# A change to a kernel

A Trainium2 kernel in Tile. Each change is traced through the code before it is run; then its result is given, and at the end why.

## The inputs

From the reference program:

~~~python
D_MODEL = 1024
BATCH = 1
SEQ = 256
DEPTH = 1
HEAD_DIM = 64
N_HEADS_A = 8
WIDTH_A = N_HEADS_A * HEAD_DIM
KV_RANK = 128
N_IDX_HEADS = 4
IDX_DIM = 64
INDEX_TOPK = 256
N_HEADS_B = 8
WIDTH_B = N_HEADS_B * HEAD_DIM
Q_BLOCK = 128
N_BUCKETS = 32
MAX_DISTANCE = 128
N_EXPERTS = 32
TOP_K = 4
D_EXPERT = 1024
SWIGLU_LIMIT = 7.0
SWIGLU_ALPHA = 1.702
MOE_BLOCK = 256
LN_EPS = 1e-5
RMS_EPS = 1e-6
DN_ALPHA = (2 * DEPTH) ** 0.25
DN_BETA = (8 * DEPTH) ** -0.25
COL_SPLITS = (WIDTH_A, KV_RANK, N_IDX_HEADS * IDX_DIM, IDX_DIM, N_IDX_HEADS,
              WIDTH_B, WIDTH_B, WIDTH_B, D_MODEL, D_MODEL)
N_COLS = sum(COL_SPLITS)
kernel_name = "hybrid_dsa_stickbreak_moe_deepnorm"
_drawn_inputs = setup_inputs
def setup_inputs(seed: int = 0) -> dict:
    key = jax.random.key(seed)
    ks = jax.random.split(key, 24)
    L, D, E, F = DEPTH, D_MODEL, N_EXPERTS, D_EXPERT
    def nrm(k, shape, s):
        return jax.random.normal(k, shape, jnp.float32) * s
    col_scale = jnp.concatenate([
        jnp.ones((sum(COL_SPLITS[:7]),), jnp.float32),
        jnp.full((WIDTH_B,), DN_BETA, jnp.float32),
        jnp.ones((2 * D,), jnp.float32)])
    return {
        "x": nrm(ks[0], (BATCH, SEQ, D), 1.0),
        "c": nrm(ks[1], (BATCH, D), 1.0),
        "rel_bias": nrm(ks[2], (N_BUCKETS, N_HEADS_A), 0.5),
        "w_ada": nrm(ks[3], (L, D, 6 * D), 0.5 * D ** -0.5),
        "b_ada": nrm(ks[4], (L, 6 * D), 0.01),
        "w_in": nrm(ks[5], (L, D, N_COLS), D ** -0.5) * col_scale,
        "g_kv": 1.0 + nrm(ks[6], (L, KV_RANK), 0.02),
        "w_uk": nrm(ks[7], (L, KV_RANK, N_HEADS_A, HEAD_DIM), KV_RANK ** -0.5),
        "w_uv": nrm(ks[8], (L, KV_RANK, N_HEADS_A, HEAD_DIM), KV_RANK ** -0.5 * DN_BETA),
        "w_a_out": nrm(ks[9], (L, WIDTH_A, D), WIDTH_A ** -0.5 * DN_BETA),
        "w_b_out": nrm(ks[10], (L, WIDTH_B, D), WIDTH_B ** -0.5 * DN_BETA),
        "w_o": nrm(ks[11], (L, D, D), D ** -0.5 * DN_BETA),
        "ln1_g": 1.0 + nrm(ks[12], (L, D), 0.02),
        "ln1_b": nrm(ks[13], (L, D), 0.01),
        "w_router": nrm(ks[14], (L, D, E), D ** -0.5),
        "b_router": nrm(ks[15], (L, E), 0.01),
        "w_gu": nrm(ks[16], (L, E, D, 2 * F), D ** -0.5),
        "b_gu": nrm(ks[17], (L, E, 2 * F), 0.01),
        "w_dn": nrm(ks[18], (L, E, F, D), F ** -0.5 * DN_BETA),
        "b_dn": nrm(ks[19], (L, E, D), 0.01),
        "ln2_g": 1.0 + nrm(ks[20], (L, D), 0.02),
        "ln2_b": nrm(ks[21], (L, D), 0.01),
    }
def setup_inputs(seed=0):
    import zlib
    import numpy as np
    out = dict(_drawn_inputs(seed))
    spreads = {}
    factors = {'rel_bias': 8.0,
     'b_ada': 8.0,
     'g_kv': 8.0,
     'w_uk': 6.267,
     'w_uv': 4.103,
     'w_a_out': 4.181,
     'ln1_g': 22.683,
     'ln1_b': 42.523,
     'b_router': 200.0,
     'b_gu': 200.0,
     'b_dn': 200.0,
     'ln2_g': 26.686,
     'ln2_b': 48.755,
     'w_b_out': 8.0,
     'w_router': 3.055,
     'w_gu': 4.088,
     'w_dn': 3.631}
    for name, (base, spread) in spreads.items():
        noise = np.random.default_rng([zlib.crc32(name.encode()), seed]).standard_normal(out[name].shape)
        drawn = base * np.exp(spread * noise) if base else spread * noise
        out[name] = __import__('jax').numpy.asarray(drawn.astype(out[name].dtype))
    for name, factor in factors.items():
        out[name] = (out[name] * factor).astype(out[name].dtype)
    return out
~~~

## The kernel

This version passes the check below. Parts that the changes do not touch are left out, as marked.

~~~python
import math
from contextlib import ExitStack
import numpy as np
import concourse.bass as bass
import concourse.tile as tile
from concourse import mybir
from concourse._compat import with_exitstack
F32 = mybir.dt.float32
F32R = mybir.dt.float32r
BF16 = mybir.dt.bfloat16
I32 = mybir.dt.int32
AF = mybir.ActivationFunctionType
ALU = mybir.AluOpType
AX = mybir.AxisListType
S = 256
D = 1024
HA = 8
HB = 8
R = 128
NIDX = 4
TOPK = 64
E = 32
F = 1024
STATIC = 2
NBIG = 6
NMID = 8
NB = 32
ALPHA = 2.0 ** 0.25
LN_EPS = 1e-5
RMS_EPS = 1e-6
NEG = -1.0e30
GONE = -3.0e38
LIMIT = 7.0
SW = 1.702
SILU_MAX = float(np.float32(SW * LIMIT / (1.0 + math.exp(-SW * LIMIT))))
def bucket_onehot():
    n = np.maximum(np.arange(384) - 127, 0)
    nf = np.maximum(n, 1).astype(np.float32)
    large = 16 + (np.log(nf / np.float32(16)) / np.float32(math.log(8.0)) * np.float32(16)).astype(np.int32)
    b = np.where(n < 16, n, np.minimum(large, NB - 1))
    return (b[None, :] == np.arange(NB)[:, None]).astype(np.float32)
class Rot:
    def __init__(self, pool, ids):
        self.pool, self.ids, self.n = pool, ids, 0
    def tile(self, shape, dt, name, tag=None):
        self.n += 1
        return self.pool.tile(shape, dt, name=name, tag=self.ids[(self.n - 1) % len(self.ids)])
@with_exitstack
def trunk_kernel(ctx: ExitStack, tc: tile.TileContext, i, out):
    nc = tc.nc
    PSUM = bass.MemoryType.PSUM
# ... lines 52 to 55 left out
    const = ctx.enter_context(tc.tile_pool(name="const", bufs=1))
    keep = ctx.enter_context(tc.tile_pool(name="keep", bufs=1))
    wring = ctx.enter_context(tc.tile_pool(name="wring", bufs=1))
    dram = ctx.enter_context(tc.tile_pool(name="dram", bufs=1, space=bass.MemoryType.DRAM))
    ident = const.tile([128, 128], F32, name="ident")
    flip = const.tile([128, 128], F32, name="flip")
    before = const.tile([128, 128], F32, name="before")
    ones = const.tile([128, 128], F32, name="ones")
    iota = const.tile([128, 256], F32, name="iota")
    tok = const.tile([128, 2], F32, name="tok")
    sel = const.tile([128, 32], F32R, name="sel")
    nc.vector.memset(ones, 1.0)
    nc.gpsimd.affine_select(ident, ones, [[-1, 128]], ALU.is_equal, 0.0, base=0, channel_multiplier=1)
    nc.gpsimd.affine_select(flip, ones, [[1, 128]], ALU.is_equal, 0.0, base=-127, channel_multiplier=1)
    nc.gpsimd.affine_select(before, ones, [[1, 128]], ALU.is_gt, 0.0, base=0, channel_multiplier=-1)
    nc.gpsimd.iota(iota, [[1, 256]], base=1, channel_multiplier=0, allow_small_or_imprecise_dtypes=True)
    nc.gpsimd.iota(tok, [[128, 2]], base=1, channel_multiplier=1, allow_small_or_imprecise_dtypes=True)
    sel4 = [const.tile([128, 32], F32, name=f"sel4{q}") for q in range(4)]
# ... lines 74 to 79 left out
    kadd = const.tile([128, E], F32, name="kadd")
    ecol = const.tile([E, 1], F32, name="ecol")
# ... lines 82 to 85 left out
    eps_ln = const.tile([128, 1], F32, name="eps_ln")
    eps_rms = const.tile([128, 1], F32, name="eps_rms")
    nc.gpsimd.memset(eps_ln, LN_EPS)
    nc.gpsimd.memset(eps_rms, RMS_EPS)
    x = keep.tile([128, 2, D], F32, name="x")
    modrow = dram.tile([4, D], F32, name="modrow")
    def row_load(dst, src, n):
        nc.sync.dma_start(dst, bass.AP(tensor=src.tensor, offset=src.offset, ap=[[0, 128], [1, n]]))
    def bcast_load(pool, src, n, name, tag=None):
        t = pool.tile([128, n], F32, name=name, tag=tag or name)
        row_load(t, src, n)
        return t
    stat_ins = []
    def layer_stats(sp, src, tag):
        st = sp.tile([128, 2, 6], F32, name="st_" + tag, tag="st", bufs=4)
        for a in range(2):
            stat_ins.append(nc.vector.bn_stats(st[:, a, :], src[:, a * 512:(a + 1) * 512]))
            if tag[0] == "x":
                tc.keep_in_program_order(stat_ins[-1])
        return finish_stats(sp, st, tag)
    def finish_stats(sp, st, tag, late=False):
        mv = sp.tile([128, 2], F32, name="mv_" + tag, tag="mv", bufs=4)
        ins = nc.vector.bn_aggr(mv, st)
        rs = sp.tile([128, 1], F32, name="rs_" + tag, tag="rs", bufs=4)
        sq = nc.scalar.activation(rs, mv[:, 1:2], AF.Sqrt, bias=eps_ln)
        if tag[0] == "x":
            tc.keep_in_program_order(ins)
            tc.keep_in_program_order(sq)
        elif not late:
            nc.vector.reciprocal(rs, rs)
        return mv, rs
    def norm_affine(dst, src, mv, rs, g, b, tmp):
        nc.vector.scalar_tensor_tensor(tmp, src, mv[:, 0:1], g, op0=ALU.subtract, op1=ALU.mult)
        nc.vector.scalar_tensor_tensor(dst, tmp, rs, b, op0=ALU.mult, op1=ALU.add)
    def norm_affine_side(sp, dst, src, mv, rs, g, b, *cols):
        shift = sp.tile([128, 1], F32, name="shift", tag="nm")
        nc.gpsimd.tensor_scalar(shift, mv[:, 0:1], rs, -1.0, op0=ALU.mult, op1=ALU.mult)
        for c in cols:
            nc.scalar.activation(dst[:, c], src[:, c], AF.Identity, scale=rs, bias=shift)
            nc.gpsimd.tensor_mul(dst[:, c], dst[:, c], g[:, c])
            nc.gpsimd.tensor_add(dst[:, c], dst[:, c], b[:, c])
    NRING = 3
    ring = Rot(wring, [f"w{q}" for q in range(NRING)])
    feed = {"loads": [], "issued": 0, "retired": 0, "tiles": {}}
    WH = wring.tile([128, 4, 1024], F32R, name="WH", tag="w3")
    WL = wring.tile([128, 4, 1024], F32R, name="WL", tag="w4")
    def queue_load(key, src, shape, n=None, pieces=1):
        feed["loads"].append((key, src, shape, n, pieces))
    def pump(ahead=NRING):
        while feed["issued"] < len(feed["loads"]) and feed["issued"] - feed["retired"] < ahead:
            key, src, shape, n, pieces = feed["loads"][feed["issued"]]
            w = ring.tile(shape, F32, name="w")
            step = shape[1] // pieces
            for k in range(0, shape[1], step):
                nc.sync.dma_start(w[:, k:k + step, :n] if n else w[:, k:k + step], src[:, k:k + step])
            feed["tiles"][key] = w
            feed["issued"] += 1
    def retire(key):
        del feed["tiles"][key]
        feed["retired"] += 1
        pump()
# ... lines 147 to 191 left out
    LA = 3
    sp = ctx.enter_context(tc.tile_pool(name="sp", bufs=1))
    wk = ctx.enter_context(tc.tile_pool(name="wk", bufs=2))
    banks = ctx.enter_context(tc.tile_pool(name="banks", bufs=1, space=PSUM))
    big = Rot(sp, ("g0", "g1", "g2"))
    pj, mm, tp = Rot(banks, ("b0", "b1", "b2")), Rot(banks, ("b3", "b4", "b5")), Rot(banks, ("b6", "b7"))
    c8 = sp.tile([8, 128], F32, name="c8", tag="vb")
    nc.sync.dma_start(c8, i["c"].rearrange("o (k p) -> (o k) p", p=128))
    b12 = sp.tile([12, 512], F32, name="b12", tag="obL")
    nc.sync.dma_start(b12, i["b_ada"].rearrange("o (k p) -> (o k) p", p=512))
    pump(1)
    for tt in range(2):
        nc.sync.dma_start(x[:, tt, :], i["x"][0, tt * 128:(tt + 1) * 128, :])
    pump()
    psc = tp.tile([128, 8], F32, name="psc", tag="tp")
    nc.tensor.transpose(psc, c8, ident[:8, :8])
    csig = sp.tile([128, 8], F32, name="csig")
    nc.scalar.activation(csig, psc, AF.Sigmoid)
    cs = sp.tile([128, 8], F32, name="cs")
    nc.vector.tensor_mul(cs, csig, psc)
    def pin(ins, j=0):
        if j < 4:
            tc.keep_in_program_order(ins)
    def ada_acc(j, step):
        w = feed["tiles"]["ada", j]
        a = wk.tile([128, 512], F32, name="ada", tag="ada")
        pin(nc.vector.tensor_scalar(a, w[:, 0, :], cs[:, 0:1], None, op0=ALU.mult), j)
        for k in range(1, 8):
            pin(nc.vector.scalar_tensor_tensor(a, w[:, k, :], cs[:, k:k + 1], a, op0=ALU.mult, op1=ALU.add), j)
            if k % step == step - 1 and k < 7:
                yield
        retire(("ada", j))
        return a
    psb = tp.tile([128, 4, 12], F32, name="psb", tag="tp")
    for q in range(4):
        nc.tensor.transpose(psb[:, q, :], b12[:, q * 128:(q + 1) * 128], ident[:12, :12])
    bcol = sp.tile([128, 4, 12], F32, name="bcol")
    nc.scalar.copy(bcol[:, :, 0:2], psb[:, :, 0:2])
    nc.scalar.activation(bcol[:, :, 2:4], psb[:, :, 2:4], AF.Copy, bias=1.0)
    def ada_cols(j, mid=()):
        w = feed["tiles"]["ada", j]
        a = wk.tile([128, 512], F32, name="ada", tag="ada")
        pscol[j] = banks.tile([128, 4], F32, name="psa", tag=f"b{j}" if j < 3 else "b6")
# ... lines 235 to 247 left out
    def ada_fin(j, g, dst):
        q = slice(2 * (g % 2), 2 * (g % 2) + 2)
        d = dst[:, 2 * g:2 * g + 2]
        tc.keep_in_program_order(nc.scalar.copy(d, pscol[j][:, q]))
        nc.gpsimd.tensor_add(d, d, bcol[:, q, j])
    pscol = {}
    def ada_rows(j, row, plus, step):
        a = yield from ada_acc(j, step)
        yield
        ps = tp.tile([128, 512], F32, name="psr", tag="tp")
        nc.tensor.matmul(ps, ones, a, start=True, stop=False)
        nc.tensor.matmul(ps, sel[:64, j:j + 1].to_broadcast([64, 128]), b2, start=False, stop=True)
        r = a[0:1, :]
        nc.scalar.activation(r, ps[0:1, :], AF.Copy, bias=plus)
        q = j % 2
        nc.gpsimd.dma_start(modrow[row:row + 1, q * 512:(q + 1) * 512], r)
    sh1 = sp.tile([128, 8], F32, name="sh1")
    sc1 = sp.tile([128, 8], F32, name="sc1")
    hH = sp.tile([128, 8, S], F32R, name="hH")
    hL = sp.tile([128, 8, S], F32R, name="hL")
    xns = sp.tile([128, 2, D], F32, name="xns", tag="gaT")
    def modulated(g):
        ada_fin(g // 2, g, sh1)
        ada_fin(2 + g // 2, g, sc1)
        pt = mm.tile([128, 2, S], F32, name="pt", tag="tp")
# ... lines 273 to 276 left out
        hf = wk.tile([128, 2, S], F32, name="hf", tag="rl")
# ... lines 278 to 284 left out
    def low_part(g):
        ks = slice(2 * g, 2 * g + 2)
        pin(nc.vector.tensor_sub(hL[:, ks, :], hfs[g], hH[:, ks, :].bitcast(F32)))
    hfs = {}
    def run(g):
        for _ in g:
            pass
    xst = []
    ada_cols(0)
    for tt in range(2):
        xst.append(layer_stats(wk, x[:, tt, :], f"x{tt}"))
    ada_cols(2)
    for tt in range(2):
# ... lines 298 to 309 left out
    rel = sp.tile([NB, HA], F32, name="rel")
    nc.sync.dma_start(rel, i["rel_bias"])
    oneh = sp.tile([NB, 384], F32, name="oneh", tag="kdup")
    nc.sync.dma_start(oneh, i["bucket"])
    wuk = sp.tile([128, 512], F32, name="wuk", tag="qiT")
    nc.sync.dma_start(wuk, i["w_uk"][0].rearrange("r h d -> r (h d)"))
    wuv = sp.tile([128, 512], F32, name="wuv")
    nc.sync.dma_start(wuv, i["w_uv"][0].rearrange("r h d -> r (h d)"))
    gkv = bcast_load(sp, i["g_kv"], R, "gkv")
    b2f = big.tile([64, 512], F32, name="b2f")
    b2 = sp.tile([64, 512], F32R, name="b2")
# ... lines 321 to 323 left out
    psf = tp.tile([HA, 384], F32, name="psf", tag="tp")
    nc.tensor.matmul(psf, rel, oneh, start=True, stop=True)
    fb = sp.tile([HA, 384], F32, name="fb", tag="g1")
    nc.scalar.copy(fb, psf)
    fd = dram.tile([HA, 384], F32, name="fd")
    nc.gpsimd.dma_start(fd, fb)
    biasT = sp.tile([128, HA, S], F32, name="biasT")
    nc.gpsimd.dma_start(biasT, bass.AP(tensor=fd.tensor, offset=fd.offset, ap=[[1, 128], [384, HA], [1, S]]))
    wukT = sp.tile([128, 4, 128], F32, name="wukT")
    pt = tp.tile([128, 4, 128], F32, name="pt", tag="tp")
# ... lines 334 to 339 left out
    def mult_T(n, evac):
        name, kp = units[n]
        if kp == 0:
            pend[name] = [pj.tile([128, 2, S], F32, name=f"psp{a}", tag="pj") for a in range(2)]
# ... lines 344 to 356 left out
    def mult_N(n, evac):
        name, kp = units[n]
        if kp == 0:
            pend[name] = [pj.tile([128, 512], F32, name=f"psn{a}", tag="pj") for a in range(2)]
# ... lines 361 to 373 left out
    kv = sp.tile([128, 2, 452], F32, name="kv")
    kdup = sp.tile([128, 2, 2, 64], F32, name="kdup")
    qaT = sp.tile([128, 4, S], F32, name="qaT")
    qbT = sp.tile([128, 4, S], F32, name="qbT")
    kbT = sp.tile([128, 4, S], F32, name="kbT")
    vb = sp.tile([128, 2, 512], F32, name="vb")
    ckv = sp.tile([128, 2, R], F32, name="ckv")
    ckT = sp.tile([128, S], F32, name="ckT")
    ckR = sp.tile([128, 2, R], F32, name="ckR", tag="sco1")
    qiT = sp.tile([128, 2, S], F32, name="qiT")
    kiT = sp.tile([128, S], F32, name="kiT")
    qlT = sp.tile([128, HA, S], F32, name="qlT")
    obH = sp.tile([128, 4, S], F32R, name="obH")
    obL = sp.tile([128, 4, S], F32R, name="obL")
    late = {}
    def evac_kv(tt, ps):
        nc.scalar.copy(kv[:, tt, :], ps)
        nc.vector.tensor_copy(kdup[:, tt], ps[:, None, 384:448].to_broadcast([128, 2, 64]))
    def evac_gate(which, q):
        def f(a, ps):
            if which not in late:
                late[which] = sp.tile([128, 8, S], F32, name=which + "T", tag="gaT" if which == "ga" else "biasT")
            nc.scalar.activation(late[which][:, 4 * q + 2 * a:4 * q + 2 * a + 2, :], ps, AF.Sigmoid)
        return f
    def to(dst):
        return lambda a, ps: nc.scalar.copy(dst[:, 2 * a:2 * a + 2, :], ps)
# ... lines 400 to 403 left out
    def head_pairs(q, lhs, rhs, n, put):
        pp = [mm.tile([128, 2, S], F32, name=f"psh{a}", tag="mm") for a in range(2)]
        for b in range(2):
            for a in range(2):
                hs = slice(a * 64, (a + 1) * 64)
                nc.tensor.matmul(pp[a][:, b, :n], lhs(hs, 2 * q + b), rhs(hs, 2 * q + b), start=True, stop=True)
        for a in range(2):
            put(slice(a, a + 3, 2), pp[a][:, :, :n])
    def rows_T(src, nb):
        pt = tp.tile([128, 4, 128], F32, name="pt", tag="tp")
        for a in range(nb):
            nc.tensor.transpose(pt[:, a, :], src[:, a * 128:(a + 1) * 128], ident)
        pT = wk.tile([128, 2, 128], F32, name="pT", tag="pT", bufs=4)
        nc.scalar.copy(pT[:, :nb, :], pt[:, :nb, :])
        return pT
    madd = []
    def sparse_prepare():
        pts = []
        for tt in range(2):
            pt = tp.tile([128, 4, 128], F32, name="pt", tag="tp")
# ... lines 424 to 429 left out
            ss = wk.tile([128, 1], F32, name="ss", tag="ss")
            sq = wk.tile([128, R], F32, name="sq", tag="ada")
# ... lines 432 to 435 left out
        for tt in range(2):
# ... lines 437 to 439 left out
            sco = sp.tile([128, nk + 8], F32, name=f"sco{tt}")
            nc.gpsimd.memset(sco[:, nk:], NEG)
            pp = [mm.tile([128, 2, S], F32, name=f"psi{a}", tag="mm") for a in range(2)]
# ... lines 443 to 446 left out
            for a in range(2):
                rl = wk.tile([128, 2, S], F32, name="rl", tag="rl")
# ... lines 449 to 459 left out
        for tt in range(2):
            rt = wk.tile([128, 1], F32, name="rt", tag="rt")
# ... lines 462 to 465 left out
        for dst, swap in ((ckT.rearrange("p (a d) -> p a d", a=2), False), (ckR, True)):
            pt = tp.tile([128, 2, 128], F32, name="pt", tag="tp")
# ... lines 468 to 471 left out
        for r in range(TOPK // 8):
            for tt in range(2):
                m8 = wk.tile([128, 8], F32, name="m8", tag="m8", bufs=4)
# ... lines 475 to 478 left out
        for tt in range(2):
            nk = 128 * (tt + 1)
            dg = slice(nk - 128, nk)
            ma = sp.tile([128, nk], F32, name=f"ma{tt}", tag="kdup" if tt else "ma0")
# ... lines 483 to 486 left out
    def absorb():
        for q in range(2):
            head_pairs(q, lambda hs, hp: wukT[hs, hp, :], lambda hs, hp: qaT[hs, hp, :], S,
                       lambda hh, ps: nc.scalar.activation(qlT[:, 4 * q:4 * q + 4][:, hh], ps, AF.Copy,
                                                           scale=64.0 ** -0.5))
            yield
    def sparse(q, tt):
        nk = 128 * (tt + 1)
        ts = slice(tt * 128, (tt + 1) * 128)
        lm = big.tile([128, 4, nk], F32, name="lm")
        mx = wk.tile([128, 4], F32, name="mx", tag="mx")
        sums = wk.tile([128, 4], F32, name="sums", tag="sums")
        back = madd[tt][:, ::-1]
        nc.gpsimd.tensor_add(lm, biasT[:, 4 * q:4 * q + 4, :nk], back[:, None, :].to_broadcast([128, 4, nk]))
        for hp in range(2):
            ps = mm.tile([128, 2, S], F32, name="psl", tag="mm")
# ... lines 503 to 520 left out
        ps = mm.tile([128, 4, 128], F32, name="pso", tag="mm")
# ... lines 522 to 529 left out
    def sparse_out():
        late["oaH"] = sp.tile([128, 4, S], F32R, name="oaH", tag="qaT")
        late["oaL"] = sp.tile([128, 4, S], F32R, name="oaL", tag="kv")
        for hq in range(2):
            ps = mm.tile([128, 2, S], F32, name="psoa", tag="mm")
# ... lines 535 to 544 left out
    for tt in range(2):
        nk = 128 * (tt + 1)
        st = sp.tile([128, 4, nk + 1], BF16, name=f"start{tt}")
# ... lines 548 to 550 left out
    def stick(q, tt):
# ... lines 552 to 555 left out
        fl = big.tile([128, 4, pw], F32, name="fl")
        be = big.tile([128, 4, nk], F32, name="be")
        nc.gpsimd.memset(fl[:, :, nk:], 0.0)
        def put(hh, ps):
            nc.scalar.activation(fl[:, hh, :nk], ps, AF.Sigmoid, scale=-0.125)
            nc.scalar.activation(be[:, hh, :], ps, AF.Sigmoid, scale=0.125)
# ... lines 562 to 575 left out
        ps = mm.tile([128, 2, 128], F32, name="psob", tag="mm")
# ... lines 577 to 589 left out
    def chain(*gs):
        for g in gs:
            yield from g
            yield
    def rows_of(js, step):
        for j in js:
            yield from ada_rows(j, j // 2 - 2, 1.0 if j // 2 == 4 else 0.0, step)
            yield
    at = [(5, sparse_prepare()), (9, absorb()), (8, rows_of((4, 5, 6, 7), 4)), (19, rows_of((8, 9, 10, 11), 3)),
# ... lines 599 to 601 left out
    def advance(n):
        live.extend(g for m, g in at if m == n)
        for g in list(live):
            try:
                next(g)
            except StopIteration:
                live.remove(g)
    conv(2)
    n = 0
    while units[n][0] in cols:
        conv(n + LA)
        name = units[n][0]
        (mult_N if name in ("kv", "vb") else mult_T)(n, evacs[name])
        advance(n)
        n += 1
# ... lines 617 to 620 left out
    l1b = big.tile([128, D], F32, name="l1b")
    row_load(l1b, i["ln1_b"], D)
    wr = sp.tile([128, 8, E], F32, name="wr", tag="ckT")
    nc.sync.dma_start(wr, i["w_router"][0].rearrange("(k p) e -> p k e", p=128))
    br = sp.tile([1, E], F32, name="br")
    nc.sync.dma_start(br, i["b_router"])
    m2 = sp.tile([8, 2, 128], F32, name="m2", tag="sco1")
    nc.sync.dma_start(m2, modrow[1:3, :].rearrange("r (k p) -> k r p", p=128))
    sc2 = big.tile([128, D], F32, name="sc2")
    row_load(sc2, modrow[2:3, :], D)
    sh2 = big.tile([128, D], F32, name="sh2")
    row_load(sh2, modrow[1:2, :], D)
    bdn = sp.tile([E, D], F32, name="bdn", tag="vb")
    nc.sync.dma_start(bdn, i["b_dn"][0])
    pt = tp.tile([128, 2, 8], F32, name="ptm")
    for r in range(2):
        nc.tensor.transpose(pt[:, r, :], m2[:, r, :], ident[:8, :8])
    mc = sp.tile([128, 2, 8], F32, name="mc")
    nc.scalar.copy(mc, pt)
    wm = [sp.tile([128, 8, E], F32, name=f"wm{r}", tag=("ckv", "kiT")[r]) for r in range(2)]
    wsum = sp.tile([128, 2, E], F32, name="wsum", tag="ma0")
    for r in range(2):
        nc.gpsimd.tensor_mul(wm[r], wr, mc[:, r, :, None].to_broadcast([128, 8, E]))
        nc.vector.tensor_reduce(wsum[:, r, :], wm[r].rearrange("p k e -> p e k"), AX.X, ALU.add)
    ps = tp.tile([128, 2, E], F32, name="pss2")
    nc.tensor.matmul(ps, ones, wsum, start=True, stop=False)
    nc.tensor.matmul(ps[:, 0, :], ones[0:1, :], br, start=False, stop=True)
    s2 = sp.tile([128, 2, E], F32, name="s2", tag="sco0")
    nc.scalar.copy(s2[:, 0, :], ps[:, 0, :])
    nc.scalar.mul(s2[:, 1, :], ps[:, 1, :], -1.0)
    gaT, gbT = late["ga"], late["gb"]
    mH = sp.tile([128, 8, S], F32R, name="mH", tag="hH")
    mL = sp.tile([128, 8, S], F32R, name="mL", tag="hL")
    for oH, oL, g, ids in ((late["oaH"], late["oaL"], gaT, (0, 1, 2, 3)), (obH, obL, gbT, (4, 5, 6, 7))):
        pp = [banks.tile([128, 2, S], F32, name=f"psbr{b}", tag=f"b{ids[b]}") for b in range(4)]
        for k in range(4):
            conv(n + LA)
            wh, wl = parts.pop(n)
            for b in range(8):
                bs = slice(b * 128, (b + 1) * 128)
                for m, (l, r) in enumerate(((wh, oH), (wh, oL), (wl, oH))):
                    nc.tensor.matmul(pp[b // 2][:, b % 2, :], l[:, 0, bs], r[:, k, :],
                                     start=(k == 0 and b % 2 == 0 and m == 0), stop=(k == 3 and m == 2),
                                     skip_group_check=True)
            n += 1
        for b in range(4):
            bs = slice(2 * b, 2 * b + 2)
            nc.vector.tensor_mul(g[:, bs, :], g[:, bs, :], pp[b])
            if g is gbT:
                nc.vector.tensor_add(gaT[:, bs, :], gaT[:, bs, :], gbT[:, bs, :])
                nc.scalar.copy(mH[:, bs, :], gaT[:, bs, :])
                nc.vector.tensor_sub(mL[:, bs, :], gaT[:, bs, :], mH[:, bs, :].bitcast(F32))
    bgu = sp.tile([128, 2 * F], F32, name="bgu", tag="biasT")
    nc.gpsimd.memset(bgu, 0.0)
    nc.sync.dma_start(bgu[0:E, :], i["b_gu"][0])
    nc.gpsimd.tensor_scalar_add(bgu[0:E, F:], bgu[0:E, F:], 1.0)
    zz = sp.tile([128, 2, D], F32, name="zz", tag="gaT")
    zst = [wk.tile([128, 2, 6], F32, name=f"zst{tt}", tag="st", bufs=4) for tt in range(2)]
    zbn = {}
    def residual(tt, nh):
        ns = slice(nh * 512, (nh + 1) * 512)
        z = zz[:, tt, ns]
        pin(nc.vector.tensor_mul(z, psy[tt, nh], gate1[:, ns]), 0 if nh else 4)
        pin(nc.vector.scalar_tensor_tensor(z, x[:, tt, ns], ALPHA, z, op0=ALU.mult, op1=ALU.add), 0 if nh else 4)
        zbn[tt, nh] = nc.vector.bn_stats(zst[tt][:, nh, :], z)
    def mult_o(tt, nh, kp):
        wh, wl = parts[n_o + 4 * nh + kp]
        ts = slice(tt * 128, (tt + 1) * 128)
        for q in range(2):
            k = 2 * kp + q
            for m, (l, r) in enumerate(((mH, wh), (mL, wh), (mH, wl))):
                nc.tensor.matmul(psy[tt, nh], l[:, k, ts], r[:, q, :], start=(k == 0 and m == 0),
                                 stop=(k == 7 and m == 2))
    n_o = n
    psy = {(tt, nh): banks.tile([128, 512], F32, name=f"psy{tt}{nh}", tag=f"b{2 * nh + tt}")
# ... lines 696 to 698 left out
        for tt in range(2):
# ... lines 700 to 702 left out
    for tt in range(2):
        residual(tt, 0)
    for tt in range(2):
# ... lines 706 to 710 left out
    xT = sp.tile([128, 8, S], F32, name="xT", tag="qlT")
    posm = sp.tile([128, 2, E], F32, name="posm")
    route = sp.tile([128, 2, E, 2], F32, name="route")
    posr = sp.tile([128, 2, E], F32, name="posr", tag="kiT")
    rouR = sp.tile([128, 2, E, 2], F32, name="rouR")
    gates = sp.tile([128, 2, E], F32, name="gates")
    capb = sp.tile([128, E], F32, name="capb")
    most_i = sp.tile([1, 2], I32, name="most_i")
    who = sp.tile([1, E], I32, name="who", tag="ckT")
    perm = sp.tile([128, E], F32, name="perm", tag="ckv")
    nc.gpsimd.memset(perm, 0.0)
    routed = sp.tile([128, 2, E], F32, name="routed")
    m8s, lgs, anchor = [], [], []
    ln2 = {}
    def normed(tt):
        z = zz[:, tt, :]
        residual(tt, 1)
        pin(zbn[tt, 1])
        mv, rs = finish_stats(wk, zst[tt], f"z{tt}", late=True)
        pin(nc.vector.scalar_tensor_tensor(z, z, mv[:, 0:1], l1g, op0=ALU.subtract, op1=ALU.mult))
        pin(nc.vector.reciprocal(rs, rs))
        pin(nc.vector.scalar_tensor_tensor(x[:, tt, :], z, rs, l1b, op0=ALU.mult, op1=ALU.add))
    def stats2(tt):
        st = wk.tile([128, 2, 6], F32, name=f"st_h{tt}", tag="st", bufs=4)
        for a in range(2):
            pin(nc.vector.bn_stats(st[:, a, :], x[:, tt, a * 512:(a + 1) * 512]))
        ln2[tt] = finish_stats(wk, st, f"h{tt}", late=True)
    def logits(tt):
        ts = slice(tt * 128, (tt + 1) * 128)
        for g in range(2):
            pt = tp.tile([128, 4, 128], F32, name="pt")
# ... lines 742 to 746 left out
        ps = mm.tile([128, E], F32, name="psrt")
# ... lines 748 to 750 left out
    def choose(tt):
        lg = wk.tile([128, E + 8], F32, name="lg", tag="lg")
# ... lines 753 to 757 left out
        m8 = wk.tile([128, 8], F32, name="m8r", tag="m8r")
# ... lines 759 to 761 left out
        lr = wk.tile([128, E + 8], F32, name="lr", tag="lr")
        pin(nc.vector.match_replace(lr, m8, lg, GONE))
        pin(nc.vector.tensor_scalar(routed[:, tt, :], lr[:, :E], -2.0e38, None, op0=ALU.is_lt))
        ps = mm.tile([128, E], F32, name="pspos")
        if tt:
            nc.tensor.matmul(ps, ones, routed[:, 0, :], start=True, stop=False)
        nc.tensor.matmul(ps, before, routed[:, tt, :], start=(tt == 0), stop=True)
        return ps
    def place(tt, ps):
        pin(nc.vector.scalar_tensor_tensor(posm[:, tt, :], ps, 1.0, routed[:, tt, :], op0=ALU.add, op1=ALU.mult))
        for a in range(STATIC):
            ins = nc.vector.tensor_scalar(A0[:, tt, a * 64:(a + 1) * 64], iota[:, :64], posm[:, tt, a:a + 1], None,
                                          op0=ALU.is_equal)
            pin(ins)
        return ins
    A0 = sp.tile([128, 2, 256], F32, name="A", tag="wukT")
    normed(0)
# ... lines 779 to 795 left out
    for tt in range(2):
        nm = wk.tile([128, 1], F32, name="nm", tag="nm")
        nc.gpsimd.tensor_scalar_mul(nm, m8s[tt][:, 0:1], -1.0)
        exs.append(wk.tile([128, E], F32, name="ex", tag="ex"))
        nc.scalar.activation(exs[tt], lgs[tt][:, :E], AF.Exp, bias=nm)
    anchor.append(placed)
    def gate_values():
        for tt in range(2):
            ex = exs[tt]
            nc.vector.tensor_mul(ex, ex, routed[:, tt, :])
            sg = wk.tile([128, 1], F32, name="sg", tag="sg")
            nc.vector.tensor_reduce(sg, ex, AX.X, ALU.add)
            nc.vector.reciprocal(sg, sg)
            nc.vector.tensor_scalar_mul(gates[:, tt, :], ex, sg)
            for r in (route, rouR):
                nc.gpsimd.tensor_copy(r[:, tt, :, 0], tok[:, tt:tt + 1].to_broadcast([128, E]))
            nc.gpsimd.tensor_scalar_mul(route[:, tt, :, 1], gates[:, tt, :], 1.0 / SW)
    def ranks():
        ps = tp.tile([128, 2, E], F32, name="pscnt")
        for tt in range(2):
            nc.tensor.matmul(ps[:, 0, :], ones, routed[:, tt, :], start=(tt == 0), stop=(tt == 1))
        kb = wk.tile([128, E], F32, name="kb", tag="cf", bufs=1)
        nc.vector.scalar_tensor_tensor(kb, ps[:, 0, :], 32.0, kadd, op0=ALU.mult, op1=ALU.add)
        nc.tensor.matmul(ps[:E, 1, 0:1], kb[0:1, :], ones[0:1, 0:1], start=True, stop=True, skip_group_check=True)
        kT = wk.tile([E, 1], F32, name="kT", tag="kT", bufs=1)
        nc.vector.tensor_copy(kT, ps[:E, 1, 0:1])
        ge = wk.tile([E, 2, E], F32, name="ge", tag="ge", bufs=1)
        nc.vector.tensor_scalar(ge[:, 0, :], kb[:E, :], kT, None, op0=ALU.is_ge)
        nc.vector.tensor_scalar(ge[:, 1, :], kb[:E, :], kT, None, op0=ALU.is_le)
        rk = wk.tile([E, 1], F32, name="rk", tag="rk", bufs=1)
        nc.vector.tensor_reduce(rk, ge[:, 0, :], AX.X, ALU.add)
        nc.vector.tensor_scalar(perm[:E, :], iota[:E, :E], rk, None, op0=ALU.is_equal)
        pr = tp.tile([128, 2, E], F32, name="psrank")
        nc.tensor.matmul(pr[0:1, 0, :], ecol, perm[:E, :], start=True, stop=True)
        nc.vector.tensor_copy(who, pr[0:1, 0, :])
        nc.tensor.matmul(pr[:, 1, :], ones[:E, :], ge[:, 1, :], start=True, stop=True, skip_group_check=True)
        c1 = wk.tile([128, 3, E], F32, name="c1", tag="c1", bufs=1)
        for a, (n, v) in enumerate(((STATIC + NBIG + NMID, 32.0), (STATIC + NBIG, 64.0), (STATIC, -64.0))):
            nc.vector.tensor_scalar(c1[:, a, :], pr[:, 1, :], n + 0.5, v, op0=ALU.is_lt, op1=ALU.mult)
        nc.vector.tensor_add(capb, c1[:, 0, :], c1[:, 1, :])
        nc.vector.scalar_tensor_tensor(capb, c1[:, 2, :], 32.0, capb, op0=ALU.add, op1=ALU.add)
        ov = wk.tile([128, E + 1], F32, name="ov", tag="ov", bufs=1)
# ... lines 838 to 841 left out
    def ranked():
        ps = tp.tile([E, 4, 128], F32, name="psT4")
        for a, src in enumerate((posm, gates)):
            for tt in range(2):
                nc.tensor.transpose(ps[:, 2 * a + tt, :], src[:, tt, :], ident)
        pT4 = sp.tile([E, 4, 128], F32, name="pT4", tag="wuv")
        nc.scalar.copy(pT4, ps)
        po = tp.tile([128, 4, E], F32, name="pssort")
        for a in range(4):
            nc.tensor.matmul(po[:, a, :], pT4[:, a, :], perm[:E, :], start=True, stop=True)
        nc.vector.tensor_copy(posr, po[:, 0:2, :])
        nc.vector.tensor_scalar_mul(rouR[:, :, :, 1], po[:, 2:4, :], 1.0 / SW)
        return pT4
    def base_sums(pT4):
        for tt in range(2):
            for nh in range(2):
                ps = tp.tile([128, 512], F32, name="psbd")
                nc.tensor.matmul(ps, pT4[:, 2 + tt, :], bdn[:, nh * 512:(nh + 1) * 512], start=True, stop=True)
                nc.scalar.copy(acc[:, tt, nh * 512:(nh + 1) * 512], ps)
    first = STATIC + NBIG + NMID
    big, mid = list(range(STATIC, STATIC + NBIG)), list(range(STATIC + NBIG, first))
    small = [r for q in range((E - first) // 2) for r in (first + q, E - 1 - q)]
    seq = list(range(STATIC))
    while small:
        seq.append(small.pop(0))
        if big:
            seq.append(big.pop(0))
            seq.append(small.pop(0))
        if mid:
            seq.append(mid.pop(0))
    tiles = [2 if STATIC <= r < STATIC + NBIG else 1 for r in seq]
    places = [32 if r >= first else 64 for r in seq]
    wide = [t * p for t, p in zip(tiles, places)]
    NXR = 5
    xring = Rot(wring, [f"w{q}" for q in range(NXR)])
    xring.n = ring.n
    xfeed = {"list": [], "issued": 0, "retired": 0, "tiles": {}}
    plan = []
# ... lines 880 to 884 left out
    at_unit = {key: n for n, key in enumerate(plan)}
    expert = {}
    def expert_of(j):
        if seq[j] < STATIC:
            return seq[j]
        if j not in expert:
            expert[j] = nc.values_load(who[0:1, seq[j]:seq[j] + 1], engines=[mybir.EngineType.SP],
                                       min_val=0, max_val=E - 1)
        return expert[j]
    def xpump():
        while xfeed["issued"] < len(plan) and xfeed["issued"] - xfeed["retired"] < NXR:
            j, part, u = plan[xfeed["issued"]]
            e = expert_of(j)
            n, src = ((2, w_gu), (4, w_dn))[part]
            w = xring.tile([128, n, 4096 // n], F32, name="wx")
            if isinstance(e, int):
                s = src[:, e, n * u:n * u + n, :]
            else:
                s = src[:, bass.ds(e, 1), n * u:n * u + n, :].rearrange("p o k c -> p (o k) c")
            nc.sync.dma_start(w, s)
            xfeed["tiles"][j, part, u] = w
            xfeed["issued"] += 1
# ... lines 907 to 916 left out
    A, XT, SL, OT, AT, YS, P, PY, ACTV = {0: A0}, {}, {}, {}, {}, {}, {}, {}, {}
    def width(g):
        return sum(wide[j] for j in groups[g])
    def one_hot(g):
        A[g] = sp.tile([128, 2, 256], F32, name="A", tag="qiT" if g % 2 else "wukT")
        for j in groups[g]:
            m = places[j]
            for t in range(tiles[j]):
                c = gof[j][1] + m * t
                for tt in range(2):
                    nc.vector.tensor_scalar(A[g][:, tt, c:c + m], iota[:, m * t:m * t + m],
                                            posr[:, tt, seq[j]:seq[j] + 1], None, op0=ALU.is_equal)
    def gather(g, kp):
        n = width(g)
        if kp == 0:
            XT[g] = sp.tile([128, 8, 256], F32, name="xt", tag="hL" if g % 2 else "qlT")
        ps = ms.tile([128, 2, 256], F32, name="psg")
        for q in range(2):
            k = 2 * kp + q
            for tt in range(2):
                nc.tensor.matmul(ps[:, q, :n], zz[:, tt, k * 128:(k + 1) * 128], A[g][:, tt, :n],
                                 start=(tt == 0), stop=(tt == 1))
        nc.scalar.copy(XT[g][:, 2 * kp:2 * kp + 2, :n], ps[:, :, :n])
    def behind(ins, n):
        if n:
            tc.keep_in_program_order(ins)
    def slots(j):
        g, c = gof[j]
        m = places[j]
        for t in range(tiles[j]):
            ps = ms.tile([128, 2], F32, name="pss")
            n = 0
            for tt in range(2):
                for h in range(128 // m):
                    behind(nc.tensor.matmul(ps[m * h:m * h + m, :], A[g][:, tt, c + m * t:c + m * t + m],
                                            rouR[:, tt, seq[j], :], start=(tt == 0), stop=(tt == 1),
                                            tile_position=(0, m * h)), n)
                    n += 1
            sl = wk.tile([128, 2], F32, name="sl", tag="sl", bufs=4)
            nc.vector.tensor_copy(sl, ps)
            ot = wk.tile([128, S], F32, name="ot", tag="pT", bufs=4)
# ... lines 958 to 960 left out
    def outs(j, t):
        if places[j] == 32:
            return [(P[j, 0, 0], 32 * b, 512 * b) for b in range(4)]
        return [(P[j, t, part], 64 * h, part * F + h * 512) for part in range(2) for h in range(2)]
    def mult_gu(j, u):
        w = xfeed["tiles"].pop((j, 0, u))
        g, c = gof[j]
        m = places[j]
        if u == 0:
            for t in range(tiles[j]):
                b = 2 * parity["gu"]
                parity["gu"] ^= 1
                for part in range(m // 32):
                    P[j, t, part] = banks.tile([128, 512], F32, name="psu", tag=f"b{b + part}")
            hot = ident[:, seq[j]:seq[j] + 1] if seq[j] < STATIC else perm[:, seq[j]:seq[j] + 1]
            for t in range(tiles[j]):
                for n, (ps, p0, c0) in enumerate(outs(j, t)):
# ... lines 978 to 986 left out
    def mult_dn(j, u):
        w = xfeed["tiles"].pop((j, 1, u))
        m = places[j]
        if u == 0:
            for t in range(tiles[j]):
                PY[j, t] = banks.tile([128, 512], F32, name="psd", tag=f"b{4 + parity['dn']}")
# ... lines 993 to 1003 left out
    def act(j):
        n = 2 * places[j]
        for t in range(tiles[j]):
            pa = P.pop((j, t, 0))
            pu = P.pop((j, t, 1)) if n == 128 else pa[64:128, :]
            gm = wk.tile([128, 512], F32, name="gm", tag="rl")
            nc.scalar.activation(gm[:n, :], pa[:n, :], AF.Silu, scale=SW)
            uc = wk.tile([128, 512], F32, name="uc", tag="ada")
            nc.vector.tensor_scalar(uc[:n, :], pu, LIMIT + 1.0, 1.0 - LIMIT, op0=ALU.min, op1=ALU.max)
            nc.vector.scalar_tensor_tensor(uc[:n, :], gm[:n, :], SILU_MAX, uc[:n, :], op0=ALU.min, op1=ALU.mult)
            ACTV[j, t] = uc
    def act_T(j):
        AT[j] = sp.tile([128, 8, 128], F32, name="at", tag="kv" if j % 2 else "qaT")
        m = places[j]
        for t in range(tiles[j]):
            uc = ACTV.pop((j, t))
            pt = ms.tile([128, 4, 128], F32, name="pta")
            for q in range(4):
                behind(nc.tensor.transpose(pt[:, q, :2 * m], uc[:2 * m, q * 128:(q + 1) * 128],
                                           ident[:2 * m, :2 * m]), q)
            nc.scalar.copy(AT[j][:, :, m * t:m * t + m].rearrange("p (h q) s -> p q h s", h=2),
                           pt[:, :, :2 * m].rearrange("p q (h s) -> p q h s", h=2))
    def y_out(j):
        for t in range(tiles[j]):
            YS[j, t] = sp.tile([128, 512], F32, name="ys", tag=("obH", "obL")[j % 2] if t == 0 else "g2")
            nc.scalar.copy(YS[j, t], PY.pop((j, t)))
    def combine(j, tt, last=False):
        pp = [ms.tile([128, 512], F32, name="psc") for _ in range(2)]
        for t in range(tiles[j]):
            for h in range(2):
                hs = slice(64 * h, 64 * h + 64)
                behind(nc.tensor.matmul(pp[h], OT[j, t][hs, tt * 128:(tt + 1) * 128], YS[j, t][hs, :],
                                        start=(t == 0), stop=(t == tiles[j] - 1)), t or h)
        for h in range(2):
            ns = slice(h * 512, (h + 1) * 512)
            nc.vector.tensor_add(acc[:, tt, ns], acc[:, tt, ns], pp[h])
            if last:
                nc.vector.bn_stats(ost[tt][:, h, :], acc[:, tt, ns])
    def add_residual(nh):
        ns = slice(nh * 512, (nh + 1) * 512)
        for tt in range(2):
            a = acc[:, tt, ns]
            nc.vector.tensor_mul(a, a, gate2[:, ns])
            nc.vector.scalar_tensor_tensor(a, x[:, tt, ns], ALPHA, a, op0=ALU.mult, op1=ALU.add)
    def y_last(j):
        for t in range(tiles[j]):
            YS[j, t] = sp.tile([128, 512], F32, name="ys", tag=("obH", "obL")[j % 2] if t == 0 else "g2")
            nc.vector.tensor_mul(YS[j, t], PY.pop((j, t)), g2h)
    def output():
        stats = [finish_stats(wk, ost[tt], f"o{tt}", late=True) for tt in range(2)]
        for mv, rs in stats:
            pin(nc.vector.reciprocal(rs, rs))
        z = [sp.tile([128, D], F32, name=f"z{tt}", tag="hL" if tt else "qlT") for tt in range(2)]
        for tt, nh in ((0, 1), (1, 0), (1, 1), (0, 0)):
            ns = slice(nh * 512, (nh + 1) * 512)
            if nh or tt:
                norm_affine(z[tt][:, ns], acc[:, tt, ns], *stats[tt], l2g[:, ns], l2b[:, ns], z[tt][:, ns])
            else:
                norm_affine_side(wk, z[tt], acc[:, tt], *stats[tt], l2g, l2b, ns)
            nc.sync.dma_start(out[0, tt * 128:(tt + 1) * 128, ns], z[tt][:, ns])
    after = {}
    def job(n, f, *a):
        after.setdefault(n, []).append((f, a))
# ... lines 1067 to 1088 left out
    acc = sp.tile([128, 2, D], F32, name="acc", tag="hH")
# ... lines 1090 to 1094 left out
    for n, (j, part, u) in enumerate(plan):
        if n == at_unit[E - 2, 0, 0]:
# ... lines 1097 to 1099 left out
            g2h = sp.tile([128, 512], F32, name="g2h", tag="b2")
# ... lines 1101 to 1104 left out
            ost = [wk.tile([128, 2, 6], F32, name=f"ost{tt}", tag="st", bufs=4) for tt in range(2)]
# ... lines 1106 to 1111 left out
    for tt in range(2):
# ... lines 1113 to 1115 left out
    with tc.If(most > 0):
        for more in range(2):
            with tc.For_i(0, E) as e:
                pc = wk.tile([128, 2], F32, name="pc", tag="ss")
                nc.vector.tensor_scalar(pc, posm[:, :, bass.ds(e, 1)].rearrange("p a o -> p (a o)"),
                                        capb[:, bass.ds(e, 1)], None, op0=ALU.subtract)
                rt = wk.tile([128, 2, 2], F32, name="rtf", tag="m8", bufs=4)
                nc.vector.tensor_copy(rt, route[:, :, bass.ds(e, 1), :].rearrange("p a o f -> p a (o f)"))
                se = sp.tile([128, 1], F32, name="se")
                nc.vector.tensor_copy(se, ident[:, bass.ds(e, 1)])
                Af = sp.tile([128, 2, 128], F32, name="Af", tag="qiT")
# ... lines 1127 to 1129 left out
                xf = sp.tile([128, 8, 128], F32, name="xf", tag="kv")
                for k in range(8):
                    ps = ms.tile([128, 128], F32, name="psxf")
# ... lines 1133 to 1136 left out
                ps = ms.tile([128, 2], F32, name="pssf")
                for tt in range(2):
                    nc.tensor.matmul(ps, Af[:, tt], rt[:, tt, :], start=(tt == 0), stop=(tt == 1))
                sl = wk.tile([128, 2], F32, name="slf", tag="sl", bufs=4)
                nc.vector.tensor_copy(sl, ps)
                ot = wk.tile([128, S], F32, name="otf", tag="pT", bufs=4)
                nc.vector.tensor_scalar(ot, iota, sl[:, 0:1], sl[:, 1:2], op0=ALU.is_equal, op1=ALU.mult)
                af = sp.tile([128, 8, 128], F32, name="af", tag="obL")
                for half in range(2):
                    pp = []
                    for a in range(2):
                        c0 = a * F + half * 512
                        w = xring.tile([128, 8, 512], F32, name="wf")
                        nc.sync.dma_start(w, w_gu[:, bass.ds(e, 1), :, c0:c0 + 512].rearrange("p o k c -> p (o k) c"))
                        ps = banks.tile([128, 512], F32, name="psgf", tag=f"b{a}")
# ... lines 1152 to 1155 left out
                    gm = wk.tile([128, 512], F32, name="gmf", tag="rl")
                    nc.scalar.activation(gm, pp[0], AF.Silu, scale=SW)
                    uc = wk.tile([128, 512], F32, name="ucf", tag="ada")
                    nc.vector.tensor_scalar(uc, pp[1], LIMIT + 1.0, 1.0 - LIMIT, op0=ALU.min, op1=ALU.max)
                    nc.vector.scalar_tensor_tensor(uc, gm, SILU_MAX, uc, op0=ALU.min, op1=ALU.mult)
                    for q in range(4):
                        pt = ms.tile([128, 128], F32, name="ptf")
                        nc.tensor.transpose(pt, uc[:, q * 128:(q + 1) * 128], ident)
                        nc.vector.tensor_copy(af[:, 4 * half + q, :], pt)
                for a in range(2):
                    ns = slice(a * 512, (a + 1) * 512)
                    w = xring.tile([128, 8, 512], F32, name="wf")
                    nc.sync.dma_start(w, w_dn[:, bass.ds(e, 1), :, ns].rearrange("p o k c -> p (o k) c"))
                    ps = banks.tile([128, 512], F32, name="psdf", tag=f"b{2 + a}")
                    for k in range(8):
                        nc.tensor.matmul(ps, af[:, k], w[:, k, :], start=(k == 0), stop=(k == 7))
                    y = wk.tile([128, 512], F32, name="yf", tag="rl")
                    nc.vector.tensor_mul(y, ps, gate2[:, ns])
                    for tt in range(2):
                        pc2 = banks.tile([128, 512], F32, name="pscf", tag=f"b{4 + tt}")
                        nc.tensor.matmul(pc2, ot[:, tt * 128:(tt + 1) * 128], y, start=True, stop=True)
                        nc.vector.tensor_add(acc[:, tt, ns], acc[:, tt, ns], pc2)
        for tt in range(2):
# ... lines 1179 to 1181 left out
_INS = ["x", "c", "rel_bias", "w_ada", "b_ada", "w_in", "g_kv", "w_uk", "w_uv", "w_a_out", "w_b_out", "w_o",
        "ln1_g", "ln1_b", "w_router", "b_router", "w_gu", "b_gu", "w_dn", "b_dn", "ln2_g", "ln2_b"]
def kernel(**inputs):
# ... lines 1185 to 1188 left out
    for name in _INS:
        a = np.ascontiguousarray(inputs[name])
        arrays[f"in_{name}_dram"] = a
        args[name] = nc.dram_tensor(f"in_{name}_dram", a.shape, mybir.dt.from_np(a.dtype), kind="ExternalInput").ap()
    a = bucket_onehot()
    arrays["in_bucket_dram"] = a
    args["bucket"] = nc.dram_tensor("in_bucket_dram", a.shape, mybir.dt.from_np(a.dtype), kind="ExternalInput").ap()
    out = nc.dram_tensor("out_0_dram", (1, S, D), F32, kind="ExternalOutput").ap()
# ... lines 1197 to 1201 left out
~~~

## The check

Each version is built for the chip and then run in the instruction-level simulator with its race detector on. The run must end, and the outputs must be finite and agree with the reference within bounds. A version can fail by a data race, a semaphore race, a deadlock, NaN or inf, wrong values, a read of memory that it has not written, or a refusal by the build. The simulator fills memory that was never written with NaN and refuses most reads of bytes that still belong to an earlier tile. Tile gives a tile its slot at its first write; tiles of one tag take their slots in the order in which the code first writes them, while other ready work may be reordered; a deadlock over slots is found when the kernel is built.

## Change 1, to the kernel above

~~~diff
--- before.py
+++ after.py
@@ -716,7 +716,7 @@
     gates = sp.tile([128, 2, E], F32, name="gates")
     capb = sp.tile([128, E], F32, name="capb")
     most_i = sp.tile([1, 2], I32, name="most_i")
-    who = sp.tile([1, E], I32, name="who", tag="ckT")
+    who = sp.tile([1, 2, E], I32, name="who", tag="ckT")
     perm = sp.tile([128, E], F32, name="perm", tag="ckv")
     nc.gpsimd.memset(perm, 0.0)
     routed = sp.tile([128, 2, E], F32, name="routed")
@@ -827,7 +827,7 @@
         nc.vector.tensor_scalar(perm[:E, :], iota[:E, :E], rk, None, op0=ALU.is_equal)
         pr = tp.tile([128, 2, E], F32, name="psrank")
         nc.tensor.matmul(pr[0:1, 0, :], ecol, perm[:E, :], start=True, stop=True)
-        nc.vector.tensor_copy(who, pr[0:1, 0, :])
+        nc.vector.tensor_copy(who[:, 0, :], pr[0:1, 0, :])
         nc.tensor.matmul(pr[:, 1, :], ones[:E, :], ge[:, 1, :], start=True, stop=True, skip_group_check=True)
         c1 = wk.tile([128, 3, E], F32, name="c1", tag="c1", bufs=1)
         for a, (n, v) in enumerate(((STATIC + NBIG + NMID, 32.0), (STATIC + NBIG, 64.0), (STATIC, -64.0))):
@@ -839,6 +839,13 @@
         nc.vector.tensor_reduce(ov[:, E:], ov[:, :E], AX.X, ALU.max)
         nc.vector.tensor_scalar_max(ov[:, E:], ov[:, E:], 0.0)
         nc.vector.tensor_copy(most_i[:, 0:1], ov[0:1, E:])
+        cT = wk.tile([E, 1], F32, name="cT", tag="cT", bufs=1)
+        pc = tp.tile([128, 2, E], F32, name="psc2")
+        for tt in range(2):
+            nc.tensor.matmul(pc[:E, 0, 0:1], routed[:, tt, :], ones[:, 0:1], start=(tt == 0), stop=(tt == 1))
+        nc.vector.tensor_copy(cT, pc[:E, 0, 0:1])
+        nc.tensor.matmul(pc[0:1, 1, :], cT, perm[:E, :], start=True, stop=True, skip_group_check=True)
+        nc.vector.tensor_copy(who[:, 1, :], pc[0:1, 1, :])
     def ranked():
         ps = tp.tile([E, 4, 128], F32, name="psT4")
         for a, src in enumerate((posm, gates)):
@@ -875,6 +882,7 @@
     NXR = 5
     xring = Rot(wring, [f"w{q}" for q in range(NXR)])
     xring.n = ring.n
+    slots_w = {}
     xfeed = {"list": [], "issued": 0, "retired": 0, "tiles": {}}
     plan = []
     for j in range(E):
@@ -886,22 +894,33 @@
     expert = {}
     def expert_of(j):
         if seq[j] < STATIC:
-            return seq[j]
+            return seq[j], None
         if j not in expert:
-            expert[j] = nc.values_load(who[0:1, seq[j]:seq[j] + 1], engines=[mybir.EngineType.SP],
-                                       min_val=0, max_val=E - 1)
+            r = seq[j]
+            e = nc.values_load(who[0:1, 0, r:r + 1], engines=[mybir.EngineType.SP], min_val=0, max_val=E - 1)
+            n = nc.values_load(who[0:1, 1, r:r + 1], engines=[mybir.EngineType.SP],
+                               min_val=0, max_val=S) if r >= first else None
+            expert[j] = e, n
         return expert[j]
     def xpump():
         while xfeed["issued"] < len(plan) and xfeed["issued"] - xfeed["retired"] < NXR:
             j, part, u = plan[xfeed["issued"]]
-            e = expert_of(j)
+            e, tokens = expert_of(j)
             n, src = ((2, w_gu), (4, w_dn))[part]
-            w = xring.tile([128, n, 4096 // n], F32, name="wx")
+            slot = xring.n % NXR
+            if slot not in slots_w:
+                slots_w[slot] = xring.tile([128, 4096], F32, name="wx")
+            else:
+                xring.n += 1
+            w = slots_w[slot].rearrange("p (n c) -> p n c", n=n)
             if isinstance(e, int):
                 s = src[:, e, n * u:n * u + n, :]
             else:
                 s = src[:, bass.ds(e, 1), n * u:n * u + n, :].rearrange("p o k c -> p (o k) c")
-            nc.sync.dma_start(w, s)
+            if tokens is None:
+                nc.sync.dma_start(w, s)
+            else:
+                nc.sync.dma_start(w, s, cond=tokens > 0)
             xfeed["tiles"][j, part, u] = w
             xfeed["issued"] += 1
     ms = Rot(banks, ("b6", "b7"))
~~~

### Trace

**Step 1. Hunks in order.**
- H1: `who` grows from `[1, E]` to `[1, 2, E]` I32, tag `ckT`.
- H2: the rank copy writes `who[:, 0, :]`.
- H3: new `cT` (tag `cT`), PSUM tile `pc` from `tp` (b6/b7), three matmuls, two VectorE copies, a write of `who[:, 1, :]`.
- H4: the dictionary `slots_w`.
- H5: `expert_of` returns a pair and loads a count for `r >= first`.
- H6: `xpump` keeps one `[128, 4096]` tile per slot of tags w0..w4, and the load becomes conditional on `tokens > 0`.

**Step 2. H1, H2.** `who` takes 64 × 4 = 256 bytes. Tag `ckT` already holds `ckT` at 1024 bytes, so nothing grows. Its first write is still the copy in `ranks`.

**Step 3. H3, values and operands.**
- `routed[:, tt, :]` is `[128, 32]` stationary and `ones[:, 0:1]` is moving. The output `[32, 1]` is the token count per expert, summed over tt = 0, 1 with one `start`. The copy into `cT` reads exactly those elements.
- The third matmul is `[32, 1]` against `perm[:E, :]`, giving `[1, 32]`. Since `perm[e, r]` is 1 where `iota` (r + 1) equals `rk[e]`, column r is the count of the expert in `who[0, r]`.
- Does its `start=True` damage the first group? The Trainium skill, "PSUM — Partial Sum Buffer", says such a matmul clears written-bits over the bank and quadrant, not data. It depends on `cT`, so the first group has already been closed and read.
- Counts are at most 256, inside `max_val=S`. The F32 to I32 copy into SBUF is exact for them.

**Step 4. H3, banks and neighbours.** In `ranks`, `ps` takes one of b6/b7, `pr` takes the other, and `pc` returns to the bank of `ps`. Can `pc` wait on something that waits on `pc`? The printed readers of `ps` are the `kb` and `kT` instructions. A further read for `ov` would lie in lines 838, left out, which also precede H3. The extra tile shifts `tp.n` by one, so `psT4` follows `pr` and `po` follows `pc`. Each predecessor's readers are written earlier, so no cycle forms. The new VectorE copies have one PSUM input each.

**Step 5. H5.** `first` = 2 + 6 + 8 = 16. Both loads read `who` rows written in `ranks`, with r in 2..31. The call site of `ranks` is left out, but both rows come from the same function. The only printed caller of `expert_of` is `xpump`, which now unpacks the pair.

**Step 6. H6, the slot counter.** Let n0 = `ring.n`.
- Load 0: slot n0 % 5 is absent, so `xring.tile` increments n and uses tag `ids[(n - 1) % 5]` = w(n0 % 5). Slot and tag agree.
- Loads 1 to 4 fill the other four slots.
- Load 5: slot n0 % 5 is present, so the code increments n by hand and reuses the tile.
- The last load L uses (n0 + L) % 5, as before the change.

Both views cover 4096 elements (2 × 2048, 4 × 1024), 16 KiB per partition, which is the old size. An expert's 8 k-chunks of `w_gu` and of `w_dn` give 4 + 2 = 6 loads, so 192 in all.

**Step 7. Reuse of one tile.** Is load L + 5 ordered after the matmuls that read load L? Tile records dependencies in trace order on one tile. The guard `issued - retired < NXR` traces load L + 5 only after one more retirement. The retiring code (in lines 1106 to 1111) is left out. The old ring needed those readers finished before the tag was released. The write-after-read edge on the shared tile now carries that ordering, and the guard keeps the write behind the readers in the trace.

**Step 8. The fallback `wf` tiles.** They still come from `xring.tile` on w0..w4. They are first written inside `tc.If`, after the last use of `slots_w` in the main loop, so the five long-lived tiles can be released first.

**Step 9. Can a slot's first write be skipped?** `seq` begins 0, 1, then 16, 2, 31, 8. The first five loads belong to j = 0 and j = 1, where `seq[j]` < STATIC, `tokens` is None, and the DMA is unconditional. Each such load fills all 4096 elements. Even in an interleaved `plan` (left out), experts 0 and 1 supply ten unconditional loads at the head. Every slot therefore holds finite weights under its own name before any `cond` load, and a skipped load leaves bytes of the same tile.

**Step 10. Is the skip taken?** `b_router` has spread 0.01 × 200 = 2. The 256 × 4 = 1024 assignments are unevenly spread, so low ranks such as 31 can have zero tokens. Both paths need to be traced.

**Step 11. The skip path, values.** Take j with count 0.
- `posm` is `(ps + 1) * routed`, which is 0 in that column, and so is `posr`. `iota` starts at 1, so `is_equal` in `one_hot` gives zero columns of `A[g]`.
- `gather` then gives zero columns of `XT`, and zero times stale finite weights is zero. The gate/up result is the bias alone, which `act` clamps: `uc` lies in [-6, 8] and `gm` is capped at `SILU_MAX`.
- `mult_dn` multiplies that by stale weights. Those weights are either `w_gu` (spread 4.088/32 ≈ 0.13) or `w_dn`, so `YS` is finite.
- In `slots`, the zero `A` gives `sl` = (0, 0). Lines 958 to 960 are left out. The printed fallback builds `ot` as `is_equal(iota, sl[0]) * sl[1]`, which is zero here. Any one-hot built from token 0 and gate 0 selects nothing, so `combine` adds 0 to `acc`.
- `base_sums` uses `gates`, which are zero for that expert.

The stale weights cannot reach the output.

**Step 12. Does the count match the routing?** `who[:, 1, :]`, `posm` and `gates` all derive from `routed` through the same `perm`. A count above zero loads the weights. A count of zero implies an all-zero `posr` column. Static experts 0 and 1 never take `cond`, since `seq[j] < STATIC` returns None.

**Step 13. The skip path, semaphores.** The Trainium skill, "DMA: Bandwidth & Descriptors", says only the full increment of 16 signals landed data. The matmuls wait for that increment. On what a conditional DMA posts when skipped, the Trainium skill does not say. `cond` is an argument of a Tile-traced `dma_start` and the kernel writes no wait of its own, so no printed line creates an unmet wait. This remains an open risk of a hang.

**Step 14. Registers.** Sixteen more values are loaded on SP, making 46 against 30. Each count is used by six loads only, and `who` has no later writer under tag `ckT` in the printed code. If all loads became ready together and stayed live, register pressure could refuse the build. No limit is given, so this is a possibility only.

**Step 15. Weighing.** No fault follows with certainty from the printed lines. Two possible ones rest on builder behaviour: a refusal over registers or over `cond` combined with a `bass.ds` source, which would come first, and a hang on a skipped load. The riskiest new access is the matmul read of a `slots_w` tile after a skipped DMA. It is closed by `if seq[j] < STATIC: return seq[j], None`, which fills all five slots unconditionally first, and by the zero one-hot from `iota` with `base=1`. The version is expected to pass.

Verdict before the run: it passes the check (chance of passing: 66 in 100).

### Result

The version passed the check. It also gave the right result on a Trainium2 chip.

## Why change 1 passed

A near version read memory that it had not written, or went out of bounds:

~~~text
RuntimeError: Attempt to read data for sbuf tensor wx_2982 (id: 299) accessed memory that's potentially conflicting with
  - wx_2850 (line 47, id: 288)
~~~

From that version to this one:

~~~diff
--- before.py
+++ after.py
@@ -883,4 +883,5 @@
     xring = Rot(wring, [f"w{q}" for q in range(NXR)])
     xring.n = ring.n
+    slots_w = {}
     xfeed = {"list": [], "issued": 0, "retired": 0, "tiles": {}}
     plan = []
@@ -907,5 +908,10 @@
             e, tokens = expert_of(j)
             n, src = ((2, w_gu), (4, w_dn))[part]
-            w = xring.tile([128, n, 4096 // n], F32, name="wx")
+            slot = xring.n % NXR
+            if slot not in slots_w:
+                slots_w[slot] = xring.tile([128, 4096], F32, name="wx")
+            else:
+                xring.n += 1
+            w = slots_w[slot].rearrange("p (n c) -> p n c", n=n)
             if isinstance(e, int):
                 s = src[:, e, n * u:n * u + n, :]
~~~

The weak point is the new `nc.sync.dma_start(w, s, cond=tokens > 0)`. When an expert of rank `first` = 16 or above has zero tokens, the load moves nothing, yet `mult_gu` and `mult_dn` still read `w`.

The near version kept `w = xring.tile([128, n, 4096 // n], F32, name="wx")`, a new tile per load. A skipped load left that tile unwritten while its slot still held an earlier `wx`. The rule comes from the check and its message: the simulator refuses most reads of bytes that still belong to an earlier tile, here `wx_2982` against `wx_2850`. The message names no reader; it is likely one of those matmuls. In the kernel before the change the same line was safe because every `dma_start(w, s)` was unconditional.

`slots_w` keeps one `[128, 4096]` tile per tag w0..w4, so a skipped load leaves that tile's own bytes. The early loads belong to static experts, for which `expert_of` returns `seq[j], None`, and each fills all 4096 elements. The stale weights are finite. A zero `posr` column never equals `iota` (`base=1`), so that expert's columns of `A[g]` are zero and its combine adds nothing. The near version's values on a chip: not run.

The trace in hindsight. Steps 9 and 11 decided it: unconditional first fills under the tile's own name, and a zero one-hot that cancels stale weights. No step that carries the verdict is found false. Step 12 is wrong in a detail: `posm` and `gates` do not pass through `perm`; `posr` and the gate column of `rouR`, made from them in `ranked`, do.

Left-out lines carried several steps: step 4 (the `ov` read), 5 (call site of `ranks`), 6 (192 loads, from the unprinted `plan`), 7 (retiring code), 9 (order of `plan`), 11 (`ot` inferred from the fallback). Step 14 rested on unknown builder behaviour, and step 13 on what a skipped DMA posts, which the skill does not say.

The build accepted the 46 loaded values, settling step 14, and `cond` with a `bass.ds` source, settling the refusal that step 15 named. The near version's message fits a skipped load, since a tile that its own load had filled would not be refused; this supports step 10. The run ended and the chip gave the right result, settling step 13 for these inputs.

To carry over. When a load into a rotating tile becomes conditional and its readers stay unconditional, check that the destination is itself a tile already written in full by an unconditional write. Then check that the stale, finite bytes are multiplied out by a zero selector before the output.
